# A change to a kernel

A Trainium2 kernel in Tile for eight cores. Each change is traced through the code before it is run; then its result is given, and at the end why.

## The inputs

From the reference program:

~~~python
D_MODEL = 2048
BATCH = 1
SEQ = 512
DEPTH = 1
CHUNK = 64
PLE_DIM = 256
D_MIX = D_MODEL
RET_WIDTH = D_MIX // 2
DIFF_WIDTH = D_MIX - RET_WIDTH
RET_HEADS = 8
RET_DV = RET_WIDTH // RET_HEADS
RET_DK = RET_DV // 2
DIFF_HEADS = 8
DIFF_DV = DIFF_WIDTH // DIFF_HEADS
DIFF_DH = DIFF_DV // 2
Q_BLOCK = 128
ROPE_BASE = 10000.0
EPS = 1e-6
RET_Q_COLS = RET_HEADS * RET_DK
RET_K_COLS = RET_HEADS * RET_DK
RET_V_COLS = RET_WIDTH
RET_G_COLS = RET_WIDTH
DIFF_Q_COLS = DIFF_HEADS * 2 * DIFF_DH
DIFF_K_COLS = DIFF_HEADS * 2 * DIFF_DH
DIFF_V_COLS = DIFF_WIDTH
DIFF_G_COLS = DIFF_WIDTH
D_IN = RET_Q_COLS + RET_K_COLS + RET_V_COLS + RET_G_COLS + DIFF_Q_COLS + DIFF_K_COLS + DIFF_V_COLS + DIFF_G_COLS
kernel_name = 'hybrid_retention_diffattn_layer'
F32 = jnp.float32
_first_inputs = setup_float32
_narrow_inputs = setup_float32
~~~

The reference program's inputs, by name, type and shape, before any split over the cores:

~~~text
x: bfloat16 [1, 512, 2048]
p: bfloat16 [1, 1, 512, 256]
attn_norm: bfloat16 [1, 2048]
w_in: bfloat16 [1, 2048, 7168]
ret_gn: bfloat16 [1, 1024]
diff_qn: bfloat16 [1, 64]
diff_kn: bfloat16 [1, 64]
diff_lq1: bfloat16 [1, 64]
diff_lk1: bfloat16 [1, 64]
diff_lq2: bfloat16 [1, 64]
diff_lk2: bfloat16 [1, 64]
diff_subln: bfloat16 [1, 128]
w_out: bfloat16 [1, 2048, 2048]
ple_norm: bfloat16 [1, 2048]
w_ple_gate: bfloat16 [1, 2048, 2048]
w_ple_proj: bfloat16 [1, 256, 2048]
~~~

## The kernel

This version passes the check below. Lines that stand in the diff are not repeated here, as marked.

~~~python
import math
import numpy as np
import ml_dtypes
import concourse.bass as bass
from concourse import mybir
F32 = mybir.dt.float32
BF = mybir.dt.bfloat16
AF = mybir.ActivationFunctionType
OP = mybir.AluOpType
AX = mybir.AxisListType
P = 128
S = 512
D = 2048
NT = S // P
NK = D // P
EPS = 1e-6
LAM_INIT = 0.8 - 0.6 * math.exp(-0.3 * 0)
NEG = -1.0e30
# ... lines 19 to 27 stand in the diff
    rotk = np.zeros((128, 128), np.float32)
    for a in range(64):
        selq[a, a] = 1.0
        selk[64 + a, a] = 1.0
    for a in range(32):
        rotq[a + 32, a] = -1.0
# ... lines 34 to 48 stand in the diff
    j = np.arange(128)[:, None]
    i = np.arange(512)[None, :]
    dist = np.abs(i - j)
    keep = (j // 64) <= (i // 64)
    for h in range(8):
        lg = np.log1p(-np.exp2(-5.0 - h))
        out[h] = np.where(keep, np.exp(dist * lg), 0.0) * (64.0 ** -0.5)
    return out.astype(np.float32).astype(ml_dtypes.bfloat16)
I32 = mybir.dt.int32
KAPPA = 2.0 ** -40
SS_MAX = 2.0 ** 48
LAM_MAX = 2.0 ** 52
EXP_MAX = 88.0
def _rsqrt(nc, pool, x, n, tag):
    sh = pool.tile([P, n], I32, name=tag + "s")
    nc.vector.tensor_scalar(sh[:], x.bitcast(I32), 1, None, OP.logical_shift_right)
# ... lines 65 to 75 stand in the diff
    x = ins["x"][0]
    w_in = ins["w_in"][0]
    w_out = ins["w_out"][0]
# ... lines 79 to 94 stand in the diff
        nc.scalar.dma_start(out=vecs[0:16, :], in_=ins["attn_norm"][0].rearrange("(k p) -> k p", p=P))
        groups = [(0, 2), (2, 2), (4, 4), (8, 4), (12, 4)]
        xs_t, w1_t = [], []
        for gi, (k0, nk) in enumerate(groups):
            xs_t.append(cp.tile([P, NT, nk * P], BF, name=f"xin{gi}"))
            w1_t.append(cp.tile([P, nk, 3, P], BF, name=f"w1_{gi}"))
        def load_x(gi):
            k0, nk = groups[gi]
            nc.sync.dma_start(
                out=xs_t[gi][:], in_=x[:, k0 * P:(k0 + nk) * P].rearrange("(t p) c -> p t c", p=P))
        load_x(0)
        pid = nc.sync.partition_id()
        gpid = nc.gpsimd.partition_id()
        w_seg = w_in.rearrange("(k p) (s c) -> p k s c", p=P, s=7)
        def load_w1(gi):
            k0, nk = groups[gi]
            for j in range(3):
                nc.sync.dma_start(out=w1_t[gi][:, :, j, :], in_=w_seg[:, k0:k0 + nk, 3 + j, bass.ds(pid * P, P)])
        load_w1(0)
# ... lines 114 to 130 stand in the diff
            in_=w_out.rearrange("(q p) c -> p q c", p=P)[:, :, bass.ds(pid * 256, 256)])
# ... lines 132 to 145 stand in the diff
            out=vecs[18:20, :], in_=ins["ple_norm"][0, bass.ds(gpid * 256, 256)].rearrange("(k p) -> k p", p=P))
        for c in range(2):
            nc.gpsimd.dma_start(out=vecs[20:21, c * 64:(c + 1) * 64], in_=ins["diff_qn"][:, :])
            nc.gpsimd.dma_start(out=vecs[21:22, c * 64:(c + 1) * 64], in_=ins["diff_kn"][:, :])
# ... lines 150 to 199 stand in the diff
        nc.vector.tensor_copy(gcol[:, 21:22], gps2[:, 21:22])
        vtok = cp.tile([P, NT], F32, name="vtok")
        nc.vector.reduce_sum(vtok[:], ssp[:], AX.X)
        nc.vector.tensor_scalar(vtok[:], vtok[:], 1.0 / D, EPS, OP.mult, OP.add)
        rs = cp.tile([P, NT], F32, name="rs")
        nc.scalar.activation(rs[:], vtok[:], AF.Sqrt)
        nc.vector.reciprocal(rs[:], rs[:])
        rs2 = cp.tile([P, NT], F32, name="rs2")
        nc.vector.tensor_tensor(rs2[:], rs[:], rs[:], OP.mult)
        rsh = cp.tile([P, NT], F32, name="rsh")
        nc.vector.tensor_scalar(rsh[:], rs[:], 0.5, None, OP.mult)
        epsv = cp.tile([P, NT], F32, name="epsv")
        nc.vector.tensor_scalar(epsv[:], vtok[:], EPS, None, OP.mult)
# ... lines 213 to 218 stand in the diff
        kss = cp.tile([P, NT, 2], F32, name="kss")
        kr = cp.tile([P, NT, 2], F32, name="kr")
        kt = cp.tile([P, NT, 2, 64], BF, name="kt")
        for hf in range(2):
            nc.scalar.activation(ksq[:, 2 * hf:2 * hf + 2, :, :].rearrange("p t a c -> p t (a c)"),
                                 a_kv[hf][:, :, 0, :], AF.Square)
        nc.vector.reduce_sum(kss[:], ksq[:], AX.X)
        nc.vector.tensor_tensor(kss[:], kss[:], epsv64[:], OP.add)
        nc.scalar.activation(kr[:], kss[:], AF.Sqrt, scale=1.0 / 64)
# ... lines 228 to 294 stand in the diff
                                     scale=qr[:, t, c:c + 1], accum_out=l2[:, c:c + 1])
                e2.append(e)
# ... lines 297 to 455 stand in the diff
~~~

## The check

Each version is built for the chip and then run in the instruction-level simulator with its race detector on. The run must end, and the outputs must be finite and agree with the reference within bounds. A version can fail by a data race, a semaphore race, a deadlock, NaN or inf, wrong values, a read of memory that it has not written, or a refusal by the build. The simulator fills memory that was never written with NaN and refuses most reads of bytes that still belong to an earlier tile. Tile gives a tile its slot at its first write; tiles of one tag take their slots in the order in which the code first writes them, while other ready work may be reordered; a deadlock over slots is found when the kernel is built.

## Change 1, to the kernel above

~~~diff
--- before.py
+++ after.py
@@ -19,9 +19,7 @@
 GROUPS = [list(range(8))]
 def input_shard_spec():
     return {}
-def _const_pack():
-    i = np.arange(128)
-    blockones = (i[:, None] // 64 == i[None, :] // 64).astype(np.float32)
+def _rope_pack():
     selq = np.zeros((128, 128), np.float32)
     rotq = np.zeros((128, 128), np.float32)
     selk = np.zeros((128, 128), np.float32)
@@ -34,15 +32,11 @@
         rotq[a, a + 32] = 1.0
         rotk[64 + a + 32, a] = -1.0
         rotk[64 + a, a + 32] = 1.0
-    mlhs = np.zeros((128, 128), np.float32)
-    mlhs[0, 0:64] = 1.0
-    mrhs = np.zeros((128, 64), np.float32)
-    mrhs[0, :] = NEG
     inv_freq = 10000.0 ** (-np.arange(32, dtype=np.float64) / 32)
     ang = np.arange(S, dtype=np.float64)[None, :] * inv_freq[:, None]
     cos = np.tile(np.cos(ang), (4, 1)).astype(np.float32)
     sin = np.tile(np.sin(ang), (4, 1)).astype(np.float32)
-    pack = np.concatenate([blockones, selq, rotq, selk, rotk, mlhs, mrhs, cos, sin], axis=1)
+    pack = np.concatenate([selq, rotq, selk, rotk, cos, sin], axis=1)
     return pack.astype(ml_dtypes.bfloat16)
 def _decay_pack():
     out = np.zeros((8, 128, 512), np.float64)
@@ -65,11 +59,23 @@
     y = pool.tile([P, n], F32, name=tag + "y")
     nc.vector.tensor_scalar(y[:].bitcast(I32), sh[:], -1.0, 1597463007.0, OP.mult, OP.add)
     t = pool.tile([P, n], F32, name=tag + "t")
-    for _ in range(3):
+    for _ in range(2):
         nc.vector.tensor_tensor(t[:], x, y[:], OP.mult)
         nc.vector.scalar_tensor_tensor(t[:], t[:], -0.5, y[:], OP.mult, OP.mult)
         nc.vector.scalar_tensor_tensor(y[:], t[:], 1.5, y[:], OP.add, OP.mult)
     return y
+class _Fill:
+    def __init__(self):
+        self.queue = []
+        self.done = 0
+    def add(self, gen):
+        self.queue.append(gen)
+    def to(self, cycles):
+        while self.done < cycles and self.queue:
+            try:
+                self.done += next(self.queue[0])
+            except StopIteration:
+                self.queue.pop(0)
 def kernel(tc, ins, outs):
     nc = tc.nc
     out = outs[0][0]
@@ -79,16 +85,26 @@
     w_g = ins["w_ple_gate"][0]
     w_p = ins["w_ple_proj"][0]
     p_in = ins["p"][0, 0]
-    consts_d = nc.inline_tensor(_const_pack(), name="kpack")
+    rope_d = nc.inline_tensor(_rope_pack(), name="krope")
     ident_d = nc.inline_tensor(np.eye(128, dtype=np.float32).astype(ml_dtypes.bfloat16), name="kident")
     decay_d = nc.inline_tensor(_decay_pack(), name="kdecay")
+    def after(inst, earlier):
+        tc.add_manual_dep(inst.ins, earlier.ins.name,
+                          mybir.DependencyInfo(mybir.DependencyClass.NoSync, mybir.DependencyReason.DATA),
+                          reason="issue order")
+        return inst
     from contextlib import ExitStack
     with ExitStack() as es:
         cp = es.enter_context(tc.sbuf_pool(name="const", bufs=1))
         wk = es.enter_context(tc.sbuf_pool(name="work", bufs=2))
         acc = es.enter_context(tc.psum_pool(name="acc", bufs=4))
-        xtp = es.enter_context(tc.psum_pool(name="xtp", bufs=2))
-        scp = es.enter_context(tc.psum_pool(name="scp", bufs=2))
+        scp = es.enter_context(tc.psum_pool(name="scp", bufs=4))
+        mall = [cp.tile([P, 8, 2, P], BF, name=f"mall{t}") for t in range(NT)]
+        hall = [cp.tile([P, 8, 129], I32, name=f"hall{t}") for t in range(NT)]
+        oall = [cp.tile([P, 8, 256], BF, name=f"oall{t}") for t in range(NT)]
+        cc = es.enter_context(tc.collective(
+            replica_groups=GROUPS, shared_outs=[t_[:] for t_ in (*mall, *hall, *oall)], sems=12))
+        es.enter_context(tc.manual_schedule(engines={mybir.EngineType.PE}))
         ident = cp.tile([P, P], BF, name="ident")
         nc.scalar.dma_start(out=ident[:], in_=ident_d[:, :])
         vecs = cp.tile([22, P], BF, name="vecs")
@@ -114,17 +130,20 @@
         for gi in range(1, len(groups)):
             load_x(gi)
             load_w1(gi)
-        pack = cp.tile([P, 6 * 128 + 64 + 1024], BF, name="pack")
-        nc.sync.dma_start(out=pack[:], in_=consts_d[:, :])
-        wqk = cp.tile([P, NK, 2, 64], BF, name="wqk")
+        wv = [cp.tile([P, 8, P], BF, name=f"wv{i}") for i in range(2)]
+        for i in range(2):
+            nc.sync.dma_start(out=wv[i][:], in_=w_seg[:, 8 * i:8 * i + 8, 1, bass.ds(pid * P, P)])
+        rope = cp.tile([P, 512 + 1024], BF, name="rope")
+        wqk = [cp.tile([P, 8, 2, 64], BF, name=f"wqk{i}") for i in range(2)]
         w_qk = w_in[:, 0:1024].rearrange("(k p) (s c) -> p k s c", p=P, s=2)
-        for j in range(2):
-            nc.sync.dma_start(out=wqk[:, :, j, :], in_=w_qk[:, :, j, bass.ds(pid * 64, 64)])
-        wv = cp.tile([P, NK, P], BF, name="wv")
-        nc.sync.dma_start(out=wv[:], in_=w_seg[:, :, 1, bass.ds(pid * P, P)])
-        wgt = cp.tile([P, NK, 2, P], BF, name="wgt")
-        nc.sync.dma_start(out=wgt[:, :, 0, :], in_=w_seg[:, :, 2, bass.ds(pid * P, P)])
-        nc.sync.dma_start(out=wgt[:, :, 1, :], in_=w_seg[:, :, 6, bass.ds(pid * P, P)])
+        for i in range(2):
+            for j in range(2):
+                nc.sync.dma_start(out=wqk[i][:, :, j, :], in_=w_qk[:, 8 * i:8 * i + 8, j, bass.ds(pid * 64, 64)])
+        nc.sync.dma_start(out=rope[:], in_=rope_d[:, :])
+        wgt = [cp.tile([P, 8, 2, P], BF, name=f"wgt{i}") for i in range(2)]
+        for i in range(2):
+            for j, seg in enumerate((2, 6)):
+                nc.sync.dma_start(out=wgt[i][:, :, j, :], in_=w_seg[:, 8 * i:8 * i + 8, seg, bass.ds(pid * P, P)])
         wo = cp.tile([P, 2, 8, 256], BF, name="wo")
         nc.sync.dma_start(
             out=wo[:].rearrange("p a r c -> p (a r) c"),
@@ -132,14 +151,29 @@
         xcol = cp.tile([P, NT, 256], BF, name="xcol")
         nc.sync.dma_start(
             out=xcol[:], in_=x.rearrange("(t p) c -> p t c", p=P)[:, :, bass.ds(pid * 256, 256)])
-        wg = cp.tile([P, NK, 256], BF, name="wg")
-        nc.sync.dma_start(
-            out=wg[:], in_=w_g.rearrange("(q p) c -> p q c", p=P)[:, :, bass.ds(pid * 256, 256)])
         wpj = cp.tile([P, 2, 256], BF, name="wpj")
         nc.sync.dma_start(
             out=wpj[:], in_=w_p.rearrange("(q p) c -> p q c", p=P)[:, :, bass.ds(pid * 256, 256)])
         pin = cp.tile([P, NT, 256], BF, name="pin")
         nc.sync.dma_start(out=pin[:], in_=p_in.rearrange("(t p) c -> p t c", p=P))
+        wg = cp.tile([P, NK, 256], BF, name="wg")
+        nc.sync.dma_start(
+            out=wg[:], in_=w_g.rearrange("(q p) c -> p q c", p=P)[:, :, bass.ds(pid * 256, 256)])
+        junkw = cp.tile([P, S], BF, name="junkw")
+        nc.vector.memset(junkw[:], 0.0)
+        ones2 = cp.tile([P, 2], BF, name="ones2")
+        nc.gpsimd.memset(ones2[:], 0.0)
+        nc.gpsimd.memset(ones2[0:64, 0:1], 1.0)
+        nc.gpsimd.memset(ones2[64:128, 1:2], 1.0)
+        mlhs = cp.tile([P, P], BF, name="mlhs")
+        nc.gpsimd.memset(mlhs[:], 0.0)
+        nc.gpsimd.memset(mlhs[0:1, 0:64], 1.0)
+        mrhs = cp.tile([P, 64], BF, name="mrhs")
+        nc.gpsimd.memset(mrhs[:], 0.0)
+        nc.gpsimd.memset(mrhs[0:1, :], NEG)
+        qz = [cp.tile([P, S], BF, name=f"qz{c}") for c in range(2)]
+        nc.gpsimd.memset(qz[0][64:128, :], 0.0)
+        nc.gpsimd.memset(qz[1][0:64, :], 0.0)
         nc.gpsimd.dma_start(out=vecs[16:17, :], in_=ins["ret_gn"][:, bass.ds(gpid * P, P)])
         nc.gpsimd.dma_start(out=vecs[17:18, :], in_=ins["diff_subln"][:, :])
         nc.gpsimd.dma_start(
@@ -150,50 +184,56 @@
         lq = cp.tile([P, 4, 64], BF, name="lq")
         for n, key in enumerate(["diff_lq1", "diff_lq2", "diff_lk1", "diff_lk2"]):
             nc.gpsimd.dma_start(out=lq[:, n, :], in_=ins[key][0:1, :].broadcast_to([P, 64]))
-        blockones = pack[:, 0:128]
-        selq = pack[:, 128:256]
-        rotq = pack[:, 256:384]
-        selk = pack[:, 384:512]
-        rotk = pack[:, 512:640]
-        mlhs = pack[:, 640:768]
-        mrhs = pack[:, 768:832]
-        cosT = pack[:, 832:1344]
-        sinT = pack[:, 1344:1856]
+        selq = rope[:, 0:128]
+        rotq = rope[:, 128:256]
+        selk = rope[:, 256:384]
+        rotk = rope[:, 384:512]
+        cosT = rope[:, 512:1024]
+        sinT = rope[:, 1024:1536]
         decay = cp.tile([P, 512], BF, name="decay")
         nc.gpsimd.dma_start(out=decay[:], in_=decay_d[bass.ds(gpid, 1), :, :].rearrange("a p c -> p (a c)"))
-        onesbf = cp.tile([P, P], BF, name="onesbf")
-        nc.gpsimd.memset(onesbf[:], 1.0)
-        qz = [cp.tile([P, S], BF, name=f"qz{c}") for c in range(2)]
-        nc.gpsimd.memset(qz[0][:], 0.0)
-        nc.gpsimd.memset(qz[1][:], 0.0)
+        warm = acc.tile([P, S], F32, name="acc")
+        for _ in range(6):
+            nc.tensor.matmul(warm[:], junkw[:, 0:P], junkw[:], start=True, stop=True)
         gcol = cp.tile([P, 22], F32, name="gcol")
-        gps = xtp.tile([P, 16], BF, name="xt")
+        gps = scp.tile([P, 16], BF, name="sc")
         nc.tensor.transpose(gps[:], vecs[0:16, :], ident[0:16, 0:16])
         nc.vector.tensor_copy(gcol[:, 0:16], gps[:])
         ssp = cp.tile([P, NT, len(groups)], F32, name="ssp")
         xT = [cp.tile([P, S], BF, name=f"xT{k}") for k in range(NK)]
         a_q = acc.tile([P, S], F32, name="acc")
         a_kv = [acc.tile([P, 2, 2, P], F32, name="acc") for _ in range(2)]
-        for gi, (k0, nk) in enumerate(groups):
-            xg = xs_t[gi]
-            for kk in range(nk):
-                k = k0 + kk
-                ps = xtp.tile([P, S], BF, name="xt")
+        where = {k0 + kk: (gi, kk) for gi, (k0, nk) in enumerate(groups) for kk in range(nk)}
+        def transpose_x(k):
+            gi, kk = where[k]
+            ps = scp.tile([P, S], BF, name="sc")
+            for t in range(NT):
+                nc.tensor.transpose(ps[:, t * P:(t + 1) * P], xs_t[gi][:, t, kk * P:(kk + 1) * P], ident[:])
+            if k % 4 == 3:
+                nc.scalar.activation(xT[k][:], ps[:], AF.Copy, scale=gcol[:, k:k + 1])
+            else:
+                nc.vector.tensor_scalar(xT[k][:], ps[:], gcol[:, k:k + 1], None, OP.mult)
+            if kk == groups[gi][1] - 1:
                 for t in range(NT):
-                    nc.tensor.transpose(ps[:, t * P:(t + 1) * P], xg[:, t, kk * P:(kk + 1) * P], ident[:])
-                nc.vector.tensor_scalar(xT[k][:], ps[:], gcol[:, k:k + 1], None, OP.mult)
-                w = w1_t[gi]
-                nc.tensor.matmul(a_q[:], w[:, kk, 0, :], xT[k][:], start=(k == 0), stop=(k == NK - 1))
-                for t in range(NT):
-                    nc.tensor.matmul(a_kv[t // 2][:, t % 2, :, :].rearrange("p a c -> p (a c)"),
-                                     xT[k][:, t * P:(t + 1) * P],
-                                     w[:, kk, 1:3, :].rearrange("p a c -> p (a c)"),
-                                     start=(k == 0 and t % 2 == 0), stop=(k == NK - 1 and t % 2 == 1))
+                    junk = wk.tile([P, 512], BF, name="junk")
+                    nc.scalar.activation(junk[:, 0:groups[gi][1] * P], xs_t[gi][:, t, :], AF.Square,
+                                         accum_out=ssp[:, t, gi:gi + 1])
+        def project1(k):
+            gi, kk = where[k]
+            w = w1_t[gi]
+            nc.tensor.matmul(a_q[:], w[:, kk, 0, :], xT[k][:], start=(k == 0), stop=(k == NK - 1))
             for t in range(NT):
-                junk = wk.tile([P, 512], BF, name="junk")
-                nc.scalar.activation(junk[:, 0:nk * P], xg[:, t, :], AF.Square,
-                                     accum_out=ssp[:, t, gi:gi + 1])
-        gps2 = xtp.tile([P, 22], BF, name="xt")
+                nc.tensor.matmul(a_kv[t // 2][:, t % 2, :, :].rearrange("p a c -> p (a c)"),
+                                 xT[k][:, t * P:(t + 1) * P],
+                                 w[:, kk, 1:3, :].rearrange("p a c -> p (a c)"),
+                                 start=(k == 0 and t % 2 == 0), stop=(k == NK - 1 and t % 2 == 1))
+        transpose_x(0)
+        transpose_x(1)
+        for k in range(NK):
+            if k + 2 < NK:
+                transpose_x(k + 2)
+            project1(k)
+        gps2 = scp.tile([P, 22], BF, name="sc")
         nc.tensor.transpose(gps2[:], vecs[0:22, :], ident[0:22, 0:22])
         nc.vector.tensor_copy(gcol[:, 16:20], gps2[:, 16:20])
         nc.vector.tensor_scalar(gcol[:, 20:21], gps2[:, 20:21], 64.0 ** -0.5, None, OP.mult)
@@ -213,6 +253,45 @@
         epsv64 = cp.tile([P, NT, 2], F32, name="epsv64")
         for c in range(2):
             nc.vector.tensor_scalar(epsv64[:, :, c], vtok[:], 64 * EPS, None, OP.mult)
+        fill = _Fill()
+        a_rv = acc.tile([P, NT, P], F32, name="acc")
+        rv = cp.tile([P, NT, P], BF, name="rv")
+        def proj_rv():
+            for k in range(NK):
+                for t in range(NT):
+                    nc.tensor.matmul(a_rv[:, t, :], xT[k][:, t * P:(t + 1) * P], wv[k // 8][:, k % 8, :],
+                                     start=(k == 0 and t == 0), stop=(k == NK - 1 and t == NT - 1))
+                yield 512
+            for t in range(NT):
+                nc.scalar.activation(rv[:, t, :], a_rv[:, t, :], AF.Copy, scale=rs2[:, t:t + 1])
+            yield 0
+        rA = cp.tile([P, S], BF, name="rA")
+        rB = cp.tile([P, S], BF, name="rB")
+        def proj_rqk():
+            a_r = acc.tile([P, S], F32, name="acc")
+            for k in range(NK):
+                nc.tensor.matmul(a_r[:], wqk[k // 8][:, k % 8, :, :].rearrange("p a c -> p (a c)"), xT[k][:],
+                                 start=(k == 0), stop=(k == NK - 1))
+                yield 512
+            nc.vector.tensor_tensor(rA[:], a_r[:], cosT, OP.mult)
+            nc.vector.tensor_tensor(rB[:], a_r[:], sinT, OP.mult)
+            yield 0
+        u = [cp.tile([P, 2, P], BF, name=f"u{t}") for t in range(NT)]
+        def proj_g(t):
+            ag = acc.tile([P, 2, P], F32, name="acc")
+            for k in range(NK):
+                nc.tensor.matmul(ag[:].rearrange("p a c -> p (a c)"), xT[k][:, t * P:(t + 1) * P],
+                                 wgt[k // 8][:, k % 8, :, :].rearrange("p a c -> p (a c)"),
+                                 start=(k == 0), stop=(k == NK - 1))
+                yield 256
+            th = wk.tile([P, 2, P], BF, name="th")
+            nc.scalar.activation(th[:], ag[:], AF.Tanh, scale=rsh[:, t:t + 1])
+            nc.vector.scalar_tensor_tensor(u[t][:], th[:], 1.0, ag[:], OP.add, OP.mult)
+            yield 0
+        fill.add(proj_rv())
+        fill.add(proj_rqk())
+        for t in range(NT):
+            fill.add(proj_g(t))
         dv = cp.tile([P, NT, P], BF, name="dv")
         kn = cp.tile([P, S], BF, name="kn")
         ksq = cp.tile([P, NT, 2, 64], F32, name="ksq")
@@ -228,67 +307,62 @@
         nc.vector.reciprocal(kr[:], kr[:])
         for hf in range(2):
             sl = slice(2 * hf, 2 * hf + 2)
-            nc.vector.tensor_tensor(
+            last_kt = nc.vector.tensor_tensor(
                 kt[:, sl, :, :], a_kv[hf][:, :, 0, :].rearrange("p t (a c) -> p t a c", a=2),
                 kr[:, sl, :].unsqueeze(3).broadcast_to([P, 2, 2, 64]), OP.mult)
+        qsq = cp.tile([P, S], BF, name="qsq")
+        nc.scalar.activation(qsq[:], a_q[:], AF.Square)
+        for c in range(2):
+            r = slice(64 * c, 64 * c + 64)
+            if c == 0:
+                nc.vector.tensor_scalar(qz[c][r, :], a_q[r, :], gcol[r, 20:21], None, OP.mult)
+            else:
+                nc.scalar.activation(qz[c][r, :], a_q[r, :], AF.Copy, scale=gcol[r, 20:21])
         for t in range(NT):
             nc.scalar.activation(dv[:, t, :], a_kv[t // 2][:, t % 2, 1, :], AF.Copy, scale=rs[:, t:t + 1])
-        kps = xtp.tile([P, S], BF, name="xt")
-        for t in range(NT):
-            nc.tensor.transpose(kps[:, t * P:(t + 1) * P], kt[:, t, :, :].rearrange("p a c -> p (a c)"), ident[:])
-        nc.scalar.activation(kn[:], kps[:], AF.Copy, scale=gcol[:, 21:22])
-        for c in range(2):
-            r = slice(64 * c, 64 * c + 64)
-            nc.vector.tensor_scalar(qz[c][r, :], a_q[r, :], gcol[r, 20:21], None, OP.mult)
-        qsq = cp.tile([P, S], BF, name="qsq")
-        nc.scalar.activation(qsq[:], a_q[:], AF.Square)
+        fill.to(4000)
         qps = scp.tile([P, NT, 2], F32, name="sc")
         for t in range(NT):
-            nc.tensor.matmul(qps[:, t, :], qsq[:, t * P:(t + 1) * P], pack[:, 0:128:64], start=True, stop=True)
+            nc.tensor.matmul(qps[:, t, :], qsq[:, t * P:(t + 1) * P], ones2[:], start=True, stop=True)
         qss = cp.tile([P, NT, 2], F32, name="qss")
         nc.vector.tensor_tensor(qss[:], qps[:], epsv64[:], OP.add)
         qr = cp.tile([P, NT, 2], F32, name="qr")
         last_sqrt = nc.scalar.activation(qr[:], qss[:], AF.Sqrt, scale=1.0 / 64)
         nc.vector.reciprocal(qr[:], qr[:])
         lm = cp.tile([P, 2, 64], F32, name="lm")
-        nc.vector.tensor_tensor(lm[:], lq[:, 0:2, :], lq[:, 2:4, :], OP.mult)
+        after(nc.vector.tensor_tensor(lm[:], lq[:, 0:2, :], lq[:, 2:4, :], OP.mult), last_kt)
         ls = cp.tile([P, 2], F32, name="ls")
         nc.vector.reduce_sum(ls[:], lm[:], AX.X)
         nc.vector.tensor_scalar(ls[:], ls[:], EXP_MAX, None, OP.min)
         le = cp.tile([P, 2], F32, name="le")
-        lam_exp = nc.scalar.activation(le[:], ls[:], AF.Exp)
-        tc.add_manual_dep(lam_exp.ins, last_sqrt.ins.name,
-                          mybir.DependencyInfo(mybir.DependencyClass.NoSync, mybir.DependencyReason.DATA),
-                          reason="keep the sqrt table until the norms are done")
+        after(nc.scalar.activation(le[:], ls[:], AF.Exp), last_sqrt)
         lamc = cp.tile([P, 2], F32, name="lamc")
-        nc.vector.memset(lamc[:, 0:1], KAPPA)
+        nc.gpsimd.memset(lamc[:, 0:1], KAPPA)
         nc.vector.scalar_tensor_tensor(lamc[:, 1:2], le[:, 1:2], -LAM_INIT, le[:, 0:1], OP.add, OP.subtract)
         nc.vector.tensor_scalar(lamc[:, 1:2], lamc[:, 1:2], KAPPA, LAM_MAX, OP.mult, OP.min)
         nc.vector.tensor_scalar(lamc[:, 1:2], lamc[:, 1:2], -LAM_MAX, None, OP.max)
-        a_r = acc.tile([P, S], F32, name="acc")
-        for k in range(NK):
-            nc.tensor.matmul(a_r[:], wqk[:, k, :, :].rearrange("p a c -> p (a c)"), xT[k][:],
-                             start=(k == 0), stop=(k == NK - 1))
-        rA = cp.tile([P, S], BF, name="rA")
-        rB = cp.tile([P, S], BF, name="rB")
-        nc.vector.tensor_tensor(rA[:], a_r[:], cosT, OP.mult)
-        nc.vector.tensor_tensor(rB[:], a_r[:], sinT, OP.mult)
-        raw = cp.tile([P, NT, 2, P], BF, name="raw")
-        ssm = cp.tile([P, 2, NT], F32, name="ssm")
-        vs = cp.tile([P, 2, NT], F32, name="vs")
+        fill.to(5000)
+        kps = scp.tile([P, S], BF, name="sc")
         for t in range(NT):
+            nc.tensor.transpose(kps[:, t * P:(t + 1) * P], kt[:, t, :, :].rearrange("p a c -> p (a c)"), ident[:])
+        nc.scalar.activation(kn[:], kps[:], AF.Copy, scale=gcol[:, 21:22])
+        raw = [cp.tile([P, 2, P], BF, name=f"raw{t}") for t in range(NT)]
+        ssm = [cp.tile([P, 2], F32, name=f"ssm{t}") for t in range(NT)]
+        state = {}
+        def scores(t):
             nk = (t + 1) * P
-            scs, e2 = [], []
+            scs = []
             mx = wk.tile([P, 2], F32, name="mx")
             l2 = wk.tile([P, 2], F32, name="l2")
             for c in range(2):
                 sc = scp.tile([P, S], F32, name="sc")
                 nc.tensor.matmul(sc[:, 0:nk], qz[c][:, t * P:(t + 1) * P], kn[:, 0:nk], start=True, stop=False)
-                nc.tensor.matmul(sc[:, nk - 64:nk], mlhs, mrhs, start=False, stop=True)
+                nc.tensor.matmul(sc[:, nk - 64:nk], mlhs[:], mrhs[:], start=False, stop=True)
                 nc.vector.reduce_max(mx[:, c:c + 1], sc[:, 0:nk], AX.X)
                 scs.append(sc)
             ngm = wk.tile([P, 2], F32, name="ngm")
             nc.vector.scalar_tensor_tensor(ngm[:], mx[:], -1.0, qr[:, t, :], OP.mult, OP.mult)
+            e2 = []
             for c in range(2):
                 e = wk.tile([P, S], BF, name=f"e{c}")
                 nc.scalar.activation(e[:, 0:nk], scs[c][:, 0:nk], AF.Exp, bias=ngm[:, c:c + 1],
@@ -297,159 +371,150 @@
             r2 = wk.tile([P, 2], F32, name="r2")
             nc.vector.reciprocal(r2[:], l2[:])
             nc.vector.tensor_tensor(r2[:], r2[:], lamc[:], OP.mult)
-            dg = []
-            for c in range(2):
-                d_ = wk.tile([P, P], BF, name=f"dg{c}")
-                nc.vector.tensor_scalar(d_[:], ident[:], r2[:, c:c + 1], None, OP.mult)
-                dg.append(d_)
-            at = scp.tile([P, S], F32, name="sc")
+            a1 = wk.tile([P, S], BF, name="a1")
+            nc.vector.tensor_scalar(a1[:, 0:nk], e2[1][:, 0:nk], r2[:, 1:2], None, OP.mult)
+            a0 = wk.tile([P, S], BF, name="a0")
+            nc.vector.scalar_tensor_tensor(a0[:, 0:nk], e2[0][:, 0:nk], r2[:, 0:1], a1[:, 0:nk], OP.mult, OP.add)
+            state[t] = a0
+        def attn_T(t):
+            nk = (t + 1) * P
+            at = scp.tile([P, S], BF, name="sc")
             for kb in range(t + 1):
-                for c in range(2):
-                    nc.tensor.matmul(at[:, kb * P:(kb + 1) * P], e2[c][:, kb * P:(kb + 1) * P], dg[c][:],
-                                     start=(c == 0), stop=(c == 1))
+                nc.tensor.transpose(at[:, kb * P:(kb + 1) * P], state[t][:, kb * P:(kb + 1) * P], ident[:])
             ats = wk.tile([P, S], BF, name="ats")
-            nc.vector.tensor_copy(ats[:, 0:nk], at[:, 0:nk])
+            if t % 2:
+                nc.scalar.copy(ats[:, 0:nk], at[:, 0:nk])
+            else:
+                nc.vector.tensor_copy(ats[:, 0:nk], at[:, 0:nk])
+            state[t] = ats
+        def attn_pv(t):
             do = scp.tile([P, P], F32, name="sc")
             for kb in range(t + 1):
-                nc.tensor.matmul(do[:], ats[:, kb * P:(kb + 1) * P], dv[:, kb, :], start=(kb == 0), stop=(kb == t))
+                nc.tensor.matmul(do[:], state[t][:, kb * P:(kb + 1) * P], dv[:, kb, :], start=(kb == 0), stop=(kb == t))
             j2 = wk.tile([P, P], F32, name="j2")
-            nc.scalar.activation(j2[:], do[:], AF.Square, accum_out=ssm[:, 1, t:t + 1])
-            nc.vector.tensor_copy(raw[:, t, 1, :], do[:])
-        a_rv = acc.tile([P, NT, P], F32, name="acc")
-        for t in range(NT):
-            for k in range(NK):
-                nc.tensor.matmul(a_rv[:, t, :], xT[k][:, t * P:(t + 1) * P], wv[:, k, :],
-                                 start=(k == 0), stop=(k == NK - 1))
-        rv = cp.tile([P, NT, P], BF, name="rv")
-        for t in range(NT):
-            nc.scalar.activation(rv[:, t, :], a_rv[:, t, :], AF.Copy, scale=rs2[:, t:t + 1])
-        qk_r = []
-        for sel, rot, nm in ((selq, rotq, "rq"), (selk, rotk, "rk")):
+            nc.scalar.activation(j2[:], do[:], AF.Square, accum_out=ssm[t][:, 1:2])
+            nc.vector.tensor_copy(raw[t][:, 1, :], do[:])
+        qk_r = [cp.tile([P, S], BF, name=nm) for nm in ("rq", "rk")]
+        def rotate(i):
+            sel, rot = ((selq, rotq), (selk, rotk))[i]
             ps = scp.tile([P, S], F32, name="sc")
             nc.tensor.matmul(ps[:], sel, rA[:], start=True, stop=False)
             nc.tensor.matmul(ps[:], rot, rB[:], start=False, stop=True)
-            sb = cp.tile([P, S], BF, name=nm)
-            nc.scalar.copy(sb[:], ps[:])
-            qk_r.append(sb)
-        rq, rk = qk_r
-        pts = []
-        for b in range(NT):
+            nc.scalar.copy(qk_r[i][:], ps[:])
+        pts = [cp.tile([P, S - b * P], BF, name=f"pt{b}") for b in range(NT)]
+        def ret_scores(b):
             n = S - b * P
             ps = scp.tile([P, S], F32, name="sc")
-            nc.tensor.matmul(ps[:, 0:n], rk[:, b * P:(b + 1) * P], rq[:, b * P:S], start=True, stop=True)
-            pt = cp.tile([P, n], BF, name=f"pt{b}")
-            nc.vector.tensor_tensor(pt[:], ps[:, 0:n], decay[:, 0:n], OP.mult)
-            pts.append(pt)
-        for t in range(NT):
+            nc.tensor.matmul(ps[:, 0:n], qk_r[1][:, b * P:(b + 1) * P], qk_r[0][:, b * P:S], start=True, stop=True)
+            nc.vector.tensor_tensor(pts[b][:], ps[:, 0:n], decay[:, 0:n], OP.mult)
+        def ret_pv(t):
             ro = scp.tile([P, P], F32, name="sc")
             for b in range(t + 1):
                 nc.tensor.matmul(ro[:], pts[b][:, (t - b) * P:(t - b + 1) * P], rv[:, b, :],
                                  start=(b == 0), stop=(b == t))
             j2 = wk.tile([P, P], F32, name="j2")
-            nc.scalar.activation(j2[:], ro[:], AF.Square, accum_out=ssm[:, 0, t:t + 1])
-            nc.vector.tensor_copy(raw[:, t, 0, :], ro[:])
-        nc.vector.scalar_tensor_tensor(vs[:, 0, :], ssm[:, 0, :], 1.0 / P, epsv[:], OP.mult, OP.add)
-        nc.vector.tensor_scalar(vs[:, 1, :], ssm[:, 1, :], 1.0 / P, EPS * KAPPA * KAPPA, OP.mult, OP.add)
-        fin = cp.tile([P, NT], F32, name="fin")
-        nc.vector.tensor_scalar(fin[:], ssm[:, 1, :], SS_MAX, 1.0 - LAM_INIT, OP.is_lt, OP.mult)
-        nc.vector.tensor_tensor(fin[:], fin[:], rsh[:], OP.mult)
-        fn = _rsqrt(nc, cp, vs[:].rearrange("p a t -> p (a t)"), 2 * NT, "fn")
-        nc.vector.tensor_tensor(fn[:, 0:NT], fn[:, 0:NT], rsh[:], OP.mult)
-        nc.vector.tensor_tensor(fn[:, NT:2 * NT], fn[:, NT:2 * NT], fin[:], OP.mult)
-        mall = [cp.tile([P, 8, 2, P], BF, name=f"mall{t}") for t in range(NT)]
-        hall = [cp.tile([P, 8, 2, P], BF, name=f"hall{t}") for t in range(NT)]
-        sall = cp.tile([P, 8, NT], F32, name="sall")
-        oall = [cp.tile([P, 8, 256], BF, name=f"oall{t}") for t in range(NT)]
-        shared = [t_[:] for t_ in (*mall, *hall, sall, *oall)]
-        with tc.collective(replica_groups=GROUPS, shared_outs=shared, sems=13) as cc:
-            for t in range(NT):
-                ag = acc.tile([P, 2, P], F32, name="acc")
-                for k in range(NK):
-                    nc.tensor.matmul(ag[:].rearrange("p a c -> p (a c)"), xT[k][:, t * P:(t + 1) * P],
-                                     wgt[:, k, :, :].rearrange("p a c -> p (a c)"),
-                                     start=(k == 0), stop=(k == NK - 1))
-                th = wk.tile([P, 2, P], BF, name="th")
-                nc.scalar.activation(th[:], ag[:], AF.Tanh, scale=rsh[:, t:t + 1])
-                u = wk.tile([P, 2, P], BF, name="u")
-                nc.vector.scalar_tensor_tensor(u[:], th[:], 1.0, ag[:], OP.add, OP.mult)
-                m = wk.tile([P, 2, P], BF, name="m")
-                for a in range(2):
-                    nc.vector.scalar_tensor_tensor(m[:, a, :], raw[:, t, a, :], fn[:, a * NT + t:a * NT + t + 1],
-                                                   u[:, a, :], OP.mult, OP.mult)
-                mp = xtp.tile([P, 2, P], BF, name="xt")
-                for a in range(2):
-                    nc.tensor.transpose(mp[:, a, :], m[:, a, :], ident[:])
-                ms = wk.tile([P, 2, P], BF, name="ms")
-                nc.vector.tensor_scalar(ms[:, 0, :], mp[:, 0, :], gcol[:, 16:17], None, OP.mult)
-                nc.scalar.activation(ms[:, 1, :], mp[:, 1, :], AF.Copy, scale=gcol[:, 17:18])
-                cc.remote_dma_broadcast_einops(
-                    mall[t][:].rearrange("p r a c -> p r (a c)"), ms[:].rearrange("p a c -> p (a c)"),
-                    remote_sem=cc.sems[t], repeat="R p f -> S p R f")
-            for t in range(NT):
-                cc.wait_inc(cc.sems[t], 16, acquire=[mall[t][:]])
-            pT = cp.tile([P, 2, S], BF, name="pT")
+            nc.scalar.activation(j2[:], ro[:], AF.Square, accum_out=ssm[t][:, 0:1])
+            nc.vector.tensor_copy(raw[t][:, 0, :], ro[:])
+        mm = [cp.tile([P, 2, P], BF, name=f"mm{t}") for t in range(NT)]
+        def norms(t):
+            vs = wk.tile([P, 2], F32, name="vs")
+            nc.vector.scalar_tensor_tensor(vs[:, 0:1], ssm[t][:, 0:1], 1.0 / P, epsv[:, t:t + 1], OP.mult, OP.add)
+            nc.vector.tensor_scalar(vs[:, 1:2], ssm[t][:, 1:2], 1.0 / P, EPS * KAPPA * KAPPA, OP.mult, OP.add)
+            fin = wk.tile([P, 2], F32, name="fin")
+            nc.vector.memset(fin[:, 0:1], 1.0)
+            nc.vector.tensor_scalar(fin[:, 1:2], ssm[t][:, 1:2], SS_MAX, 1.0 - LAM_INIT, OP.is_lt, OP.mult)
+            nc.vector.tensor_scalar(fin[:], fin[:], rsh[:, t:t + 1], None, OP.mult)
+            fn = _rsqrt(nc, wk, vs[:], 2, "fn")
+            nc.vector.tensor_tensor(fn[:], fn[:], fin[:], OP.mult)
             for a in range(2):
-                ps = xtp.tile([P, S], BF, name="xt")
+                nc.vector.scalar_tensor_tensor(mm[t][:, a, :], raw[t][:, a, :], fn[:, a:a + 1],
+                                               u[t][:, a, :], OP.mult, OP.mult)
+        def send_m(t):
+            mp = scp.tile([P, 2, P], BF, name="sc")
+            for a in range(2):
+                nc.tensor.transpose(mp[:, a, :], mm[t][:, a, :], ident[:])
+            ms = cp.tile([P, 2, P], BF, name=f"ms{t}")
+            nc.vector.tensor_scalar(ms[:, 0, :], mp[:, 0, :], gcol[:, 16:17], None, OP.mult)
+            nc.scalar.activation(ms[:, 1, :], mp[:, 1, :], AF.Copy, scale=gcol[:, 17:18])
+            cc.remote_dma_broadcast_einops(
+                mall[t][:].rearrange("p r a c -> p r (a c)"), ms[:].rearrange("p a c -> p (a c)"),
+                remote_sem=cc.sems[t], repeat="R p f -> S p R f")
+            cc.wait_inc(cc.sems[t], 16, acquire=[mall[t][:]])
+        pT = cp.tile([P, 2, S], BF, name="pT")
+        pp = cp.tile([P, NT, 256], F32, name="pp")
+        def p_T():
+            for a in range(2):
+                ps = scp.tile([P, S], BF, name="sc")
                 for t in range(NT):
                     nc.tensor.transpose(ps[:, t * P:(t + 1) * P], pin[:, t, a * P:(a + 1) * P], ident[:])
                 nc.scalar.copy(pT[:, a, :], ps[:])
-            pp = cp.tile([P, NT, 256], F32, name="pp")
-            for t in range(NT):
-                ps = scp.tile([P, 256], F32, name="sc")
-                for a in range(2):
-                    nc.tensor.matmul(ps[:], pT[:, a, t * P:(t + 1) * P], wpj[:, a, :], start=(a == 0), stop=(a == 1))
-                nc.scalar.activation(pp[:, t, :], ps[:], AF.Copy, scale=0.5)
-            hb = cp.tile([P, NT, 2, P], BF, name="hb")
-            part = cp.tile([P, NT], F32, name="part")
-            for t in range(NT):
-                hp = acc.tile([P, 2, P], F32, name="acc")
+        def p_proj(t):
+            ps = scp.tile([P, 256], F32, name="sc")
+            for a in range(2):
+                nc.tensor.matmul(ps[:], pT[:, a, t * P:(t + 1) * P], wpj[:, a, :], start=(a == 0), stop=(a == 1))
+            nc.scalar.activation(pp[:, t, :], ps[:], AF.Copy, scale=0.5)
+        hb = cp.tile([P, NT, 256], BF, name="hb")
+        hs = [cp.tile([P, 129], I32, name=f"hs{t}") for t in range(NT)]
+        def proj_out(t):
+            hp = acc.tile([P, 256], F32, name="acc")
+            for a in range(2):
+                for r in range(8):
+                    nc.tensor.matmul(hp[:], mall[t][:, r, a, :], wo[:, a, r, :],
+                                     start=(a == 0 and r == 0), stop=(a == 1 and r == 7))
+            nc.vector.tensor_tensor(hb[:, t, :], hp[:], xcol[:, t, :], OP.add)
+            j3 = wk.tile([P, 256], F32, name="j3")
+            nc.scalar.activation(j3[:], hb[:, t, :], AF.Square, accum_out=hs[t][:, 128:129].bitcast(F32))
+        def send_h(t):
+            hx = scp.tile([P, 2, P], BF, name="sc")
+            for ct in range(2):
+                nc.tensor.transpose(hx[:, ct, :], hb[:, t, ct * P:(ct + 1) * P], ident[:])
+            nc.vector.tensor_scalar(hs[t][:, 0:64].bitcast(BF), hx[:, 0, :], gcol[:, 18:19], None, OP.mult)
+            nc.scalar.activation(hs[t][:, 64:128].bitcast(BF), hx[:, 1, :], AF.Copy, scale=gcol[:, 19:20])
+            cc.remote_dma_broadcast_einops(hall[t][:], hs[t][:], remote_sem=cc.sems[4 + t], repeat="R p f -> S p R f")
+            cc.wait_inc(cc.sems[4 + t], 16, acquire=[hall[t][:]])
+        def gate(t):
+            gp = acc.tile([P, 256], F32, name="acc")
+            for r in range(8):
                 for ct in range(2):
-                    nc.tensor.matmul(hp[:, ct, :], xcol[:, t, ct * P:(ct + 1) * P], ident[:], start=True, stop=False)
-                    for a in range(2):
-                        for r in range(8):
-                            nc.tensor.matmul(hp[:, ct, :], wo[:, a, r, ct * P:(ct + 1) * P], mall[t][:, r, a, :],
-                                             start=False, stop=(a == 1 and r == 7))
-                hs = wk.tile([P, 2, P], BF, name="hs")
-                nc.vector.tensor_scalar(hs[:, 0, :], hp[:, 0, :], gcol[:, 18:19], None, OP.mult)
-                nc.vector.tensor_scalar(hs[:, 1, :], hp[:, 1, :], gcol[:, 19:20], None, OP.mult)
-                cc.remote_dma_broadcast_einops(
-                    hall[t][:].rearrange("p r a c -> p r (a c)"), hs[:].rearrange("p a c -> p (a c)"),
-                    remote_sem=cc.sems[4 + t], repeat="R p f -> S p R f")
-                h2 = wk.tile([P, 2, P], BF, name="h2")
-                nc.scalar.activation(h2[:], hp[:], AF.Square)
-                hc = wk.tile([P, 2, P], BF, name="hc")
-                nc.scalar.copy(hc[:], hp[:])
-                sp = scp.tile([P, 1], F32, name="sc")
-                for ct in range(2):
-                    nc.tensor.matmul(sp[:], h2[:, ct, :], onesbf[:, 0:1], start=(ct == 0), stop=(ct == 1))
-                nc.vector.tensor_copy(part[:, t:t + 1], sp[:])
-                hx = xtp.tile([P, 2, P], BF, name="xt")
-                for ct in range(2):
-                    nc.tensor.transpose(hx[:, ct, :], hc[:, ct, :], ident[:])
-                nc.scalar.copy(hb[:, t, :, :], hx[:])
-            for t in range(NT):
-                cc.wait_inc(cc.sems[4 + t], 16, acquire=[hall[t][:]])
-            cc.remote_dma_broadcast_einops(sall[:], part[:], remote_sem=cc.sems[8], repeat="R p f -> S p R f")
-            cc.wait_inc(cc.sems[8], 16, acquire=[sall[:]])
-            hss = cp.tile([P, NT], F32, name="hss")
-            nc.vector.reduce_sum(hss[:], sall[:].rearrange("p r t -> p t r"), AX.X)
+                    nc.tensor.matmul(gp[:], hall[t][:, r, ct * 64:(ct + 1) * 64].bitcast(BF), wg[:, r * 2 + ct, :],
+                                     start=(r == 0 and ct == 0), stop=(r == 7 and ct == 1))
+            hss = wk.tile([P, 1], F32, name="hss")
+            nc.vector.reduce_sum(hss[:], hall[t][:, :, 128:129].bitcast(F32).rearrange("p r a -> p (r a)"), AX.X)
             nc.vector.tensor_scalar(hss[:], hss[:], 1.0 / D, EPS, OP.mult, OP.add)
-            rh = _rsqrt(nc, cp, hss[:], NT, "rh")
+            rh = _rsqrt(nc, wk, hss[:], 1, "rh")
             nc.vector.tensor_scalar(rh[:], rh[:], 0.5, None, OP.mult)
-            for t in range(NT):
-                gp = acc.tile([P, 256], F32, name="acc")
-                for r in range(8):
-                    for ct in range(2):
-                        nc.tensor.matmul(gp[:], hall[t][:, r, ct, :], wg[:, r * 2 + ct, :],
-                                         start=(r == 0 and ct == 0), stop=(r == 7 and ct == 1))
-                th = wk.tile([P, 256], BF, name="tg")
-                nc.scalar.activation(th[:], gp[:], AF.Tanh, scale=rh[:, t:t + 1])
-                o1 = wk.tile([P, 256], F32, name="o1")
-                nc.vector.scalar_tensor_tensor(o1[:], th[:], 1.0, pp[:, t, :], OP.add, OP.mult)
-                ob = wk.tile([P, 256], BF, name="ob")
-                nc.vector.tensor_tensor(ob[:], o1[:], hb[:, t, :, :].rearrange("p a c -> p (a c)"), OP.add)
-                cc.remote_dma_broadcast_einops(oall[t][:], ob[:], remote_sem=cc.sems[9 + t], repeat="R p f -> S p R f")
-            for t in range(NT):
-                cc.wait_inc(cc.sems[9 + t], 16, acquire=[oall[t][:]])
-            for t in range(NT):
-                nc.sync.dma_start(out=out[t * P:(t + 1) * P, :], in_=oall[t][:].rearrange("p r c -> p (r c)"))
+            th = wk.tile([P, 256], BF, name="tg")
+            nc.scalar.activation(th[:], gp[:], AF.Tanh, scale=rh[:])
+            o1 = wk.tile([P, 256], F32, name="o1")
+            nc.vector.scalar_tensor_tensor(o1[:], th[:], 1.0, pp[:, t, :], OP.add, OP.mult)
+            ob = cp.tile([P, 256], BF, name=f"ob{t}")
+            nc.vector.tensor_tensor(ob[:], o1[:], hb[:, t, :], OP.add)
+            cc.remote_dma_broadcast_einops(oall[t][:], ob[:], remote_sem=cc.sems[8 + t], repeat="R p f -> S p R f")
+            cc.wait_inc(cc.sems[8 + t], 16, acquire=[oall[t][:]])
+            nc.sync.dma_start(out=out[t * P:(t + 1) * P, :], in_=oall[t][:].rearrange("p r c -> p (r c)"))
+        steps = [
+            (6500, scores, 0), (7500, scores, 1), (10000, attn_T, 0), (11000, attn_pv, 0), (11000, scores, 2),
+            (13000, attn_T, 1), (14000, attn_pv, 1), (14500, scores, 3), (16000, attn_T, 2), (17200, rotate, 0),
+            (17200, attn_pv, 2), (17700, rotate, 1), (19000, attn_T, 3), (19500, ret_scores, 0), (19800, ret_scores, 1),
+            (20500, attn_pv, 3), (20500, ret_scores, 2), (20800, ret_scores, 3), (21500, ret_pv, 0), (21800, ret_pv, 1),
+            (22300, ret_pv, 2), (22600, ret_pv, 3), (22600, norms, 0), (24400, send_m, 0), (24600, norms, 1), (26000, send_m, 1),
+            (28700, norms, 2), (29800, send_m, 2), (30000, proj_out, 0), (32000, send_h, 0),
+        ]
+        for at, fn_, t in steps:
+            fill.to(at)
+            fn_(t)
+        fill.to(1 << 30)
+        norms(3)
+        p_T()
+        send_m(3)
+        for t in range(NT):
+            p_proj(t)
+        proj_out(1)
+        proj_out(2)
+        send_h(1)
+        proj_out(3)
+        send_h(2)
+        gate(0)
+        send_h(3)
+        for t in range(1, NT):
+            gate(t)
~~~

### Trace

1. Hunks in order.
- Host pack: `_rope_pack` drops blockones, mlhs and mrhs.
- `_rsqrt`: two Newton trips instead of three. `_Fill` is new.
- Pools: `xtp` goes, `scp` gets `bufs=4`. `mall`, `hall`, `oall` and the collective (`sems=12`) move to the top, and PE gets a manual schedule.
- Loads: `wv`, `wqk` and `wgt` are split in halves. `rope`, `junkw`, `ones2`, `mlhs`, `mrhs` are new, and `qz` is half zeroed.
- Phase 1: `warm` matmuls, then `transpose_x` two ahead of `project1`.
- Projections become generators. `u`, `raw`, `ssm`, `mm`, `ms`, `hs`, `ob` become one tile per `t`.
- Attention: `a1`/`a0` and PE transposes replace the diagonal matmuls.
- Output: `hp` is token-major, `hall` is int32 with 129 words, waits follow each send, and a `steps` table drives PE.

2. Constants. The pack is now 4*128 + 2*512 = 1536 columns, as is `rope`. Slices 0, 128, 256, 384, 512, 1024 follow the order `[selq, rotq, selk, rotk, cos, sin]`. The old `pack[:, 0:128:64]` was columns 0 and 64 of blockones: ones on partitions 0-63 and on 64-127. `ones2` writes exactly these after a full zero. `mlhs` and `mrhs` are zeroed, then row 0 is set, as before. In `qz[0]`, rows 64-127 are zeroed and rows 0-63 come from `a_q`; `qz[1]` is the mirror, so every byte is written.

3. PSUM size. Four `acc` slots and four `scp` slots, each at most 512 fp32 = 2 KiB, fill the eight banks the Trainium skill gives per partition. Nothing is left over, and nothing more is asked for.

4. Can the `acc` order lock? First writes run `warm`, `a_q`, `a_kv[0]`, `a_kv[1]`, `a_rv`, `a_r`, `ag0`..`ag3`, `hp0`. `a_rv` is the fifth and needs `warm` freed; `warm` has only its six matmuls, all earlier on PE. `fill.to(4000)` emits 8 trips of 512 into `a_rv`. `a_r` starts past 8192, in `fill.to(10000)`, and needs `a_q` freed: its readers `qsq` and `qz` stand before `fill.to(4000)`. `ag0` and `ag1` need the `a_kv` tiles, whose readers `ksq`, `kt` and `dv` also stand earlier. `ag2` needs `a_rv` freed by the `rv` copies, and `ag3` needs `a_r` freed by `rA` and `rB`. At 30000, `ag3` is open and `hp0` takes the slot of `ag0`, which ends with `u[0]`. No PE instruction waits on something later in PE order.

5. Does each generator tail run before its consumer? The loop is `while self.done < cycles`, so a tail runs only when the target exceeds the exact count.
- `rv`: count 8192, run in `fill.to(10000)`; first use at 21500.
- `rA`, `rB`: `fill.to(16000)` stops at 16384; `fill.to(17200)` runs the tail, just before `rotate(0)`.
- `u[0]`: count 20480; `fill.to(20500)` runs it, and `norms(0)` is at 22600.
- `u[1]`: count 24576. `fill.to(24400)` stops there; `fill.to(24600)` finds 24576 < 24600 and runs the tail before `norms(1)`.
- `u[2]`: count 28672 < 28700, so the tail runs before `norms(2)`.
- `u[3]`: `fill.to(1 << 30)` empties the queue before `norms(3)`.
The margin is 20 to 28 cycles in places, but it is deterministic counting, not timing.

6. `scp` and `wk` slots. `scores(0)` and `scores(1)` take four `sc`; `attn_T(0)` needs the first freed, which its own `reduce_max` and `Exp` do. `a0` has two slots: `a0(2)` needs `a0(0)`, read last by `attn_T(0)`, which stands before `scores(2)`; `a0(3)` needs `attn_T(1)`, at 13000 before 14500. `ats(2)` needs `attn_pv(0)` and `ats(3)` needs `attn_pv(1)`, both earlier. In phase 1 at most three `ps` are pending, each freed by one copy. No cycle appears.

7. Accumulation bits. `a_rv` puts four column ranges in one bank, with `start` only at `k == 0 and t == 0`. By the Trainium skill's PSUM page, first_mm clears the bits of the whole bank on the written quadrants, so t=1..3 at k=0 overwrite and later trips add. `start` on every `t` would wipe partial sums in this k-outer order; the printed condition avoids that. PE work interleaved by `fill` goes to other banks. `qps` opens and closes each column pair in turn and never adds. `scores` adds the mask with `start=False` onto columns the first matmul wrote.

8. Differential attention. The old product was e0·diag(r0) + e1·diag(r1), transposed. Now `a1 = e1*r2[1]` and `a0 = e0*r2[0] + a1`, then plain bf16 transposes into a bf16 `at`. The sign is still inside `lamc[:, 1]`. One extra bf16 rounding of `a1` is added. Values near 2^-40 square to about 2^-80, inside fp32.

9. Norms. Old: the retention column got `rsh`, the differential column (ss < SS_MAX)·(1-LAM_INIT)·`rsh`. New: `fin` is [1, gate] times `rsh[:, t:t + 1]`, the same. `ssm[t]` column 0 comes from `ret_pv`, column 1 from `attn_pv`, both before `norms(t)`. For t=3, `ret_pv` is at 22600. Two Newton trips from the bit-trick seed leave a relative error near 5e-6, far under bf16 rounding.

10. Output layout. `hp[token, c]` = sum over `mall[t][:, r, a, :]` (channel, token) and `wo[:, a, r, :]`: contraction over channels, correct. `xcol` is added on VectorE, with one PSUM input. `hs` words 0-63 and 64-127 hold 128 bf16 each (channel by token); word 128 holds the token's square sum as fp32. The stride per rank is 516 bytes, so the bf16 view starts on 4-byte boundaries. `gate` takes `wg[:, r * 2 + ct, :]`, channel r*256 + ct*128 + p, matching. `reduce_sum` adds eight words at stride 129; the rearrange merges a size-1 dimension, and whether it accepts that stride is the builder's matter. The kept `"a p c -> p (a c)"` likewise merges a size-1 dimension, though an outer one. A small doubt stays.

11. Semaphores. Sends use `cc.sems[t]`, `[4 + t]`, `[8 + t]`: indices 0..11 with `sems=12`, one per transfer. Each `wait_inc(..., 16)` meets one broadcast round. Could cores block one another? Each core emits send before wait for the same tile. `proj_out(0)` blocks PE at 30000 only on `mall[0]`, sent at 24400 by every core. `send_h(0)` needs `mall[0]` alone; `gate(0)` needs `hall[0]`, sent earlier by all. Following the order around the cores gives no cycle.

12. Reuse of remote sources. `ms`, `hs` and `ob` are `cp` tiles named per `t`, so no later tile takes their bytes. `mall`, `hall` and `oall` are local-read only after the `acquire` wait. The collective now opens before the loads; apart from the broadcasts, nothing printed writes the shared tiles locally.

13. Space. Adding the printed tiles: shared 49280, `xin` and `w1` 28672, weights, rope and pins about 41000, `xT` 16384, other const tiles about 40000, `wk` about 19500. The total is near 197000 bytes against about 212800, about 16000 spare.

14. New operands. GpSimd memsets hit SBUF only. `after` links two VectorE or two ScalarE instructions, each to an earlier one, so it adds no cycle. The ScalarE copies with a `[P, 1]` scale read PSUM and write SBUF, which is legal.

15. Weighing. No certain fault remains. The riskiest new access is `norms(1)` reading `u[1]`, closed by 24576 < 24600 in `while self.done < cycles`. Next come the stride-129 merge and the early collective, whose builder handling is unseen. The forecast is a pass.

Verdict before the run: it passes the check (chance of passing: 80 in 100).

### Result

The version passed the check.

## Why change 1 passed

A near version read memory that it had not written, or went out of bounds:

~~~text
concourse.bass_interp.WorkerFailure: Worker process crashed during simulation: 1 (exit code 1), 2 (exit code 1), 3 (exit code 1), 4 (exit code 1), 5 (exit code 1), 6 (exit code 1), 7 (exit code 1), 8 (exit code 1)
Worker 1 raised RuntimeError: Attempt to read data for sbuf tensor u1_491 (id: 98) accessed memory that's uninitialized
(The other workers' errors are in this exception's `raised`, and on stderr.)
~~~

From that version to this one (the hunks that bear on the fault; 4 others are left out):

~~~diff
--- before.py
+++ after.py
@@ -498,6 +498,6 @@
             (17200, attn_pv, 2), (17700, rotate, 1), (19000, attn_T, 3), (19500, ret_scores, 0), (19800, ret_scores, 1),
             (20500, attn_pv, 3), (20500, ret_scores, 2), (20800, ret_scores, 3), (21500, ret_pv, 0), (21800, ret_pv, 1),
-            (22300, ret_pv, 2), (22600, ret_pv, 3), (22600, norms, 0), (22900, norms, 1), (24400, send_m, 0), (25000, send_m, 1), (25000, norms, 2),
-            (25500, norms, 3), (28400, send_m, 2), (30000, proj_out, 0), (32000, send_h, 0),
+            (22300, ret_pv, 2), (22600, ret_pv, 3), (22600, norms, 0), (24400, send_m, 0), (24600, norms, 1), (26000, send_m, 1),
+            (28700, norms, 2), (29800, send_m, 2), (30000, proj_out, 0), (32000, send_h, 0),
         ]
         for at, fn_, t in steps:
@@ -505,4 +505,5 @@
             fn_(t)
         fill.to(1 << 30)
+        norms(3)
         p_T()
         send_m(3)
~~~

The riskiest place was the `steps` table, which decides by counting whether `u[t]` is written above `norms(t)` in program order. `norms(t)` reads `u[t][:, a, :]`. The only writer is the tail of `proj_g(t)`, run when `while self.done < cycles` still holds after all 16 of its trips. Trips of 512 for `proj_rv` and `proj_rqk`, then 256 for each `proj_g`, put the ends at 8192, 16384, 20480, 24576, 28672 and 32768.

The passing table puts `norms(1)` at 24600 and `norms(2)` at 28700, each above its count. `norms(3)` follows `fill.to(1 << 30)`.

The near version had `(22900, norms, 1)`. There the count stops at 23040, with 10 of the 16 trips of `proj_g(1)` emitted, so the read of `u[1]` stood above its write in the code. The message names `u1_491` as uninitialized. By the same count, 25000 and 25500 were too early for `u[2]` and `u[3]`; no message shows those. Four other hunks also differ and are not printed; the message names only `u1_491`.

The deciding count comes from the code, with the message as confirmation; the rule behind it is Tile's, which tracks dependences through a tile's access history and so orders a read after a write only if the write was traced first.

On a chip. No chip run of this version is shown, and a pass in the simulator leaves that open.

The trace in hindsight. Step 5 decided it: it counted 24576 against 24600 and 28672 against 28700, and placed `u[3]` behind `fill.to(1 << 30)`. Step 15 named `norms(1)` reading `u[1]`, the tile in the near version's message. Step 13 is loose in its terms: "The total is near 197000" does not follow from them, since 49280 + 28672 + 41000 + 16384 + 40000 + 19500 = 194836; counted tile by tile the total is 196800, so the last two terms are low and "about 16000 spare" holds. Either way it fits. The pass settles step 10's doubt about the merged stride and step 15's about the early collective, for the build and simulator only.

To carry over. When work is emitted by a counted filler between hand-placed steps, compute the count at which each filler's final write is emitted, and check that every step reading that tile stands strictly after it.
